# A change to a kernel

A Trainium2 kernel in Tile for eight cores. Each change is traced through the code before it is run; then its result is given, and at the end why.

## The inputs

From the reference program:

~~~python
D_MODEL = 1024
BATCH = 1
SEQ = 256
DEPTH = 1
D_RNN = 1024
RG_BLOCKS = 4
RG_BW = D_RNN // RG_BLOCKS
CONV_W = 4
RG_C = 8.0
N_HEADS = 16
N_KV = 4
HEAD_DIM = 64
HPG = N_HEADS // N_KV
CMP_LEN = 32
CMP_STRIDE = 16
CMP_HID = 256
SEL_LEN = 64
SEL_TOPN = 16
WINDOW = 512
Q_BLK = 64
D_FF = -(-8 * D_MODEL // (3 * 256)) * 256
EPS = 1e-6
FORCE_SCORE = 1e6
Q_W = N_HEADS * HEAD_DIM
KV_W = N_KV * HEAD_DIM
IN_SPLITS = (D_RNN, D_RNN, Q_W, KV_W, KV_W, KV_W, KV_W, KV_W, KV_W, 3 * N_HEADS, 2 * D_MODEL)
D_IN = sum(IN_SPLITS)
kernel_name = "hawk_nsa_parallel_gated_hybrid"
_drawn_inputs = setup_float32
def setup_float32(seed: int = 0) -> dict:
    key = jax.random.key(0)
    ks = jax.random.split(key, 32)
    f32 = jnp.float32
    L = DEPTH
    def nrm(k, shape, fan_in):
        return jax.random.normal(k, shape, f32) * (fan_in ** -0.5)
    a0 = jax.random.uniform(ks[8], (L, D_RNN), f32, 0.9, 0.999)
    return {
        "x": jax.random.normal(ks[0], (BATCH, SEQ, D_MODEL), f32),
        "norm1": 1.0 + 0.02 * jax.random.normal(ks[1], (L, D_MODEL), f32),
        "w_in": nrm(ks[2], (L, D_MODEL, D_IN), D_MODEL),
        "conv_w": nrm(ks[3], (L, CONV_W, D_RNN), CONV_W),
        "conv_b": 0.01 * jax.random.normal(ks[4], (L, D_RNN), f32),
        "rg_wa": nrm(ks[5], (L, RG_BLOCKS, RG_BW, RG_BW), RG_BW),
        "rg_ba": 0.01 * jax.random.normal(ks[6], (L, D_RNN), f32),
        "rg_wi": nrm(ks[7], (L, RG_BLOCKS, RG_BW, RG_BW), RG_BW),
        "rg_bi": 0.01 * jax.random.normal(ks[9], (L, D_RNN), f32),
        "rg_lambda": jnp.log(a0) - jnp.log1p(-a0),
        "q_norm": 1.0 + 0.02 * jax.random.normal(ks[10], (L, HEAD_DIM), f32),
        "k_norm": 1.0 + 0.02 * jax.random.normal(ks[11], (L, 3, HEAD_DIM), f32),
        "cmp_pos_k": 0.02 * jax.random.normal(ks[12], (L, CMP_LEN, HEAD_DIM), f32),
        "cmp_pos_v": 0.02 * jax.random.normal(ks[13], (L, CMP_LEN, HEAD_DIM), f32),
        "cmp_k_w1": nrm(ks[14], (L, CMP_LEN * HEAD_DIM, CMP_HID), CMP_LEN * HEAD_DIM),
        "cmp_k_w2": nrm(ks[15], (L, CMP_HID, HEAD_DIM), CMP_HID),
        "cmp_v_w1": nrm(ks[16], (L, CMP_LEN * HEAD_DIM, CMP_HID), CMP_LEN * HEAD_DIM),
        "cmp_v_w2": nrm(ks[17], (L, CMP_HID, HEAD_DIM), CMP_HID),
        "w_rg_out": nrm(ks[18], (L, D_RNN, D_MODEL), D_RNN),
        "w_nsa_out": nrm(ks[19], (L, Q_W, D_MODEL), Q_W),
        "w_o": nrm(ks[20], (L, D_MODEL, D_MODEL), D_MODEL),
        "norm2": 1.0 + 0.02 * jax.random.normal(ks[21], (L, D_MODEL), f32),
        "w_gate": nrm(ks[22], (L, D_MODEL, D_FF), D_MODEL),
        "w_up": nrm(ks[23], (L, D_MODEL, D_FF), D_MODEL),
        "w_down": nrm(ks[24], (L, D_FF, D_MODEL), D_FF),
    }
def setup_float32(seed=0):
    import zlib
    import numpy as np
    out = dict(_drawn_inputs(seed))
    spreads = {}
    factors = {'norm1': 6.776,
     'conv_b': 7.174,
     'rg_ba': 38.505,
     'rg_bi': 34.521,
     'q_norm': 8.0,
     'k_norm': 8.0,
     'cmp_pos_k': 41.208,
     'cmp_pos_v': 64.0,
     'norm2': 13.037}
    for name, (base, spread) in spreads.items():
        noise = np.random.default_rng([zlib.crc32(name.encode()), seed]).standard_normal(out[name].shape)
        drawn = base * np.exp(spread * noise) if base else spread * noise
        out[name] = __import__('jax').numpy.asarray(drawn.astype(out[name].dtype))
    for name, factor in factors.items():
        out[name] = (out[name] * factor).astype(out[name].dtype)
    return out
def setup_inputs():
    return {k: jnp.asarray(v).astype(jnp.bfloat16) for k, v in setup_float32(0).items()}
~~~

## The kernel

This version passes the check below. Parts that the changes do not touch are left out, as marked.

~~~python
# ... lines 1 to 3 stand in the diff
F32 = mybir.dt.float32
BF = mybir.dt.bfloat16
ALU = mybir.AluOpType
ACTF = mybir.ActivationFunctionType
AX = mybir.AxisListType
C8 = ("core_a", "core_b", "hbm")
C4 = ("core_a", "core_b")
GROUPS = [list(range(8))]
def input_shard_spec():
    return {
# ... lines 14 to 19 left out
        "rg_lambda": (None, C8),
# ... lines 21 to 24 left out
        "w_down": (None, C8, None),
    }
def kernel(tc, ins, outs):
# ... lines 28 to 37 stand in the diff
        tc.sbuf_pool(name="act", bufs=1) as act,
        tc.sbuf_pool(name="tmp", bufs=2) as tmp,
        tc.psum_pool(name="pa", bufs=2) as pool_a,
# ... lines 41 to 46 stand in the diff
            return pool.tile(shape, dt, name=name, tag=tag)
        xin = act.tile([128, 2, 1024], BF, name="xin")
        prow1 = cst.tile([8, 128], BF, name="prow1")
        prow = cst.tile([64, 128], BF, name="prow")
# ... lines 51 to 67 stand in the diff
        def warm(n, tag="r"):
            p = ps([128, 512], name="pwarm", tag=tag)
            for _ in range(n):
                T.matmul(p[:], lhsT=ones[:], rhs=wz[:], start=True, stop=True)
        preload(ACTF.Softplus, one1[:, 0:1], "dm0")
        for dst, src in ((prow[29:30, 0:64], ins["q_norm"][:, :]), (prow[29:30, 64:128], ins["q_norm"][:, :]),
                         (prow[30:31, :], ins["k_norm"][0, 1:3].rearrange("(o a) d -> o (a d)", o=1)),
                         (prow[31:32, 0:64], ins["k_norm"][:, 0]),
                         (prow[32:48, :], ins["cmp_pos_k"][0].rearrange("(j l) d -> j (l d)", l=2)),
                         (prow[48:64, :], ins["cmp_pos_v"][0].rearrange("(j l) d -> j (l d)", l=2)),
                         (prow[16:24, :], ins["conv_w"][0].rearrange("w (h p) -> (w h) p", p=128)),
                         (prow[24:26, :], ins["conv_b"][0].rearrange("(h p) -> h p", p=128)),
                         (prow[26:27, :], ins["rg_ba"][:, :]), (prow[27:28, :], ins["rg_bi"][:, :]),
                         (prow[8:16, :], ins["norm2"][0].rearrange("(k p) -> k p", p=128))):
            G.dma_start(out=dst, in_=src)
        wi = w_in.rearrange("(k p) n -> p k n", p=128)
        w_q = wts.tile([128, 8, 128], BF, name="w_q")
# ... lines 85 to 92 stand in the diff
        for dst, src in ((0, 2), (1, 4), (2, 3), (3, 5)):
            SP.dma_start(out=w_nat[:, :, dst * 64:(dst + 1) * 64],
# ... lines 95 to 101 stand in the diff
        SP.dma_start(out=w_c1[:, 0], in_=ins["cmp_k_w1"][0].rearrange("(j p) h -> p j h", p=128))
        SP.dma_start(out=w_c2[:, 0], in_=ins["cmp_k_w2"][0].rearrange("(j p) h -> p j h", p=128))
        SP.dma_start(out=w_rx[:], in_=wi[:, :, bass.ds(sp_grp * 256, 256)])
        SP.dma_start(out=w_a[:, 0], in_=ins["rg_wa"][0, 0].rearrange("(k p) n -> p k n", p=128))
        SP.dma_start(out=w_a[:, 1], in_=ins["rg_wi"][0, 0].rearrange("(k p) n -> p k n", p=128))
        SP.dma_start(out=w_c1[:, 1], in_=ins["cmp_v_w1"][0].rearrange("(j p) h -> p j h", p=128))
        SP.dma_start(out=w_c2[:, 1], in_=ins["cmp_v_w2"][0].rearrange("(j p) h -> p j h", p=128))
        SP.dma_start(out=w_ry[:], in_=wi[:, :, bass.ds(sp_pid * 128 + 1024, 128)])
        w_ro = wts.tile([128, 1024], BF, name="w_ro")
        SP.dma_start(out=w_ro[:], in_=ins["w_rg_out"][0])
        for m in range(2):
            SP.dma_start(out=w_mg[:, :, m, :], in_=wi[:, :, bass.ds(sp_pid * 128 + (4656 + 1024 * m), 128)])
# ... lines 114 to 120 stand in the diff
        SP.dma_start(out=w_o[:, 4:8], in_=ins["w_o"][0, 512:1024].rearrange("(k p) n -> p k n", p=128))
        w_g = wts.tile([128, 8, 352], BF, name="w_g")
        SP.dma_start(out=w_g[:], in_=ins["w_gate"][0].rearrange("(k p) n -> p k n", p=128))
        w_u = wts.tile([128, 8, 352], BF, name="w_u")
        SP.dma_start(out=w_u[:], in_=ins["w_up"][0].rearrange("(k p) n -> p k n", p=128))
        w_d = wts.tile([128, 3, 1024], BF, name="w_d")
        SP.dma_start(out=w_d[:, 0:2, :], in_=ins["w_down"][0, 0:256].rearrange("(k p) n -> p k n", p=128))
        SP.dma_start(out=w_d[0:96, 2, :], in_=ins["w_down"][0, 256:352])
# ... lines 129 to 132 left out
        perm = cst.tile([128, 128], BF, name="perm")
        V.tensor_copy(perm[:, 0:64], ident[:, 64:128])
        V.tensor_copy(perm[:, 64:128], ident[:, 0:64])
        bones = cst.tile([128, 2], BF, name="bones")
        V.memset(bones[:], 0.0)
        V.memset(bones[0:64, 0:1], 1.0)
# ... lines 139 to 144 stand in the diff
        par1 = cst.tile([128, 8], F32, name="par1")
        V.tensor_copy(par1[:], pps1[:])
# ... lines 147 to 163 stand in the diff
        V.tensor_scalar(out=ssx[:], in0=ssx[:], scalar1=1.0 / 1024, scalar2=1e-6, op0=ALU.mult, op1=ALU.add)
        rsx = act.tile([128, 2], F32, name="rsx")
# ... lines 166 to 171 stand in the diff
                T.matmul(p[:], lhsT=w(k), rhs=hT[:, k, :], start=(k == 0), stop=(k == 7 and not lo))
            if lo:
                for k in range(8):
# ... lines 175 to 210 stand in the diff
        cm01 = cst.tile([128, 2, 2, 15], F32, name="cm01")
        cmb = cst.tile([128, 2, 2, 15], F32, name="cmb")
        kcT = act.tile([128, 15], BF, name="kcT")
        vc = act.tile([128, 64], BF, name="vc")
        pcT = act.tile([128, 4, 128], BF, name="pcT")
        zx = act.tile([128, 2, 260], BF, name="zx")
        pcn = act.tile([128, 4, 16], BF, name="pcn")
# ... lines 218 to 227 stand in the diff
        S.copy(qz[64:128, 3, :], pq[64:128, :])
        rq = act.tile([128, 2, 2], F32, name="rq")
        rq0 = act.tile([128, 4], F32, name="rq0")
        def q_swap():
            pqs = ps([128, 256], name="pqs")
            T.matmul(pqs[:], lhsT=perm[:], rhs=qz[:, 0, :], start=True, stop=False)
# ... lines 234 to 239 stand in the diff
            for i in range(2):
                V.tensor_scalar(out=rq0[:, 2 * i:2 * i + 2], in0=prq[:, 2 * i:2 * i + 2], scalar1=1.0 / 64,
                                scalar2=eqk[:, i:i + 1], op0=ALU.mult, op1=ALU.add)
            G.tensor_tensor(out=rq[:].rearrange("p a b -> p (a b)"), in0=rq0[:], in1=mhalf[:, 0:4], op=ALU.pow)
# ... lines 244 to 247 left out
        rk = act.tile([128, 4], F32, name="rk")
        gt = act.tile([128, 2, 3, 2], F32, name="gt")
        pns = []
        def nat(i):
            p = ps([128, 304], name="pnat", tag="s")
            for k in range(8):
                T.matmul(p[:], lhsT=hT[:, k, i * 128:(i + 1) * 128], rhs=w_nat[:, k, :], start=(k == 0), stop=False)
# ... lines 255 to 260 stand in the diff
                             accum_out=ssk[:, 2 * i + a:2 * i + a + 1])
            V.tensor_scalar(out=ssk[:, 2 * i:2 * i + 2], in0=ssk[:, 2 * i:2 * i + 2], scalar1=1.0 / 64,
                            scalar2=eqk[:, i:i + 1], op0=ALU.mult, op1=ALU.add)
# ... lines 264 to 277 stand in the diff
                V.tensor_scalar(out=gt[:, i], in0=gth[:, i, :].rearrange("p (b h) -> p b h", b=3)[:, :, bass.ds(v_pid * 2, 2)],
                                scalar1=0.5, scalar2=0.5, op0=ALU.mult, op1=ALU.add)
        sums = act.tile([128, 2, 4], F32, name="sums")
        mx = act.tile([128, 2, 4], F32, name="mx")
        nb = act.tile([128, 2, 4], F32, name="nb")
        P0 = act.tile([128, 4, 128], BF, name="P0")
        P1 = act.tile([128, 4, 256], BF, name="P1")
        rs = act.tile([128, 2, 4], F32, name="rs")
        PT0 = act.tile([128, 4, 128], BF, name="PT0")
        PT1 = act.tile([128, 4, 2, 128], BF, name="PT1")
        sps = []
        def scores():
            s0 = ps([128, 4, 128], name="s0", tag="s")
            sps.append(s0)
# ... lines 292 to 317 stand in the diff
            V.reciprocal(rs[:, i, c0:c1], sums[:, i, c0:c1])
            V.tensor_tensor(out=rs[:, i, c0:c1].rearrange("p (h a) -> p h a", a=2), in0=rs[:, i, c0:c1].rearrange("p (h a) -> p h a", a=2),
                            in1=gt[:, i, 1:3, hs_[0]:hs_[-1] + 1].rearrange("p a h -> p h a"), op=ALU.mult)
            P = P0 if i == 0 else P1
            for c in range(c0, c1):
                V.tensor_scalar(out=P[:, c, :], in0=P[:, c, :], scalar1=rs[:, i, c:c + 1], scalar2=None, op0=ALU.mult)
        def ptrans(i, h):
            if i == 0:
                pt0 = ps([128, 4, 128], BF, name="pt0", tag="s")
                for c in range(4):
                    T.transpose(pt0[:, c, :], P0[:, c, :], ident[:])
                V.tensor_copy(PT0[:], pt0[:])
            else:
                pt1 = ps([128, 2, 2, 128], BF, name="pt1", tag="s")
# ... lines 332 to 338 stand in the diff
        tl = act.tile([128, 256], F32, name="tl")
        a2 = act.tile([128, 256], F32, name="a2")
        m2 = act.tile([128, 256], F32, name="m2")
        u = act.tile([128, 256], F32, name="u")
        hs = act.tile([128, 256], F32, name="hs")
# ... lines 344 to 357 stand in the diff
                T.matmul(p[:], lhsT=w_a[:, m, k, :], rhs=xr[:, k, :], start=(k == 0), stop=(k == 1))
            S.activation(out=thg[:, m, :], in_=p[:], func=ACTF.Tanh, scale=0.5, bias=hb[:, m:m + 1])
        def rg_a():
            S.activation(out=av[:], in_=thg[:, 0, :], func=ACTF.Exp, scale=sp4[:, 1:2], bias=sp4[:, 1:2])
# ... lines 362 to 367 stand in the diff
            S.activation(out=m2[:], in_=m2[:], func=ACTF.Sqrt)
            preload(ACTF.Exp, m2[:, 1:2], "dm2")
        def rg_scan():
            V.memset(m2[:, 0:1], 1.0)
            V.tensor_tensor(out=u[:], in0=u[:], in1=m2[:], op=ALU.mult)
            V.tensor_tensor_scan(out=hs[:], data0=av[:], data1=u[:], initial=0.0, op0=ALU.mult, op1=ALU.add)
# ... lines 374 to 385 left out
        def out_proj(w, act_in, dst, tags):
            for n2 in range(4):
                p = ps([128, 2, 256], name="po", tag=tags[n2])
                for n in range(2):
                    T.matmul(p[:, n, :], lhsT=w[:, (2 * n2 + n) * 128:(2 * n2 + n + 1) * 128], rhs=act_in, start=True, stop=True)
                if n2 % 2 == 0:
# ... lines 392 to 402 stand in the diff
        yb_r = act.tile([128, 8, 8, 32], BF, name="yb_r")
        cb = ps([128, 512], name="cb", tag="c")
# ... lines 405 to 408 left out
        hidx = act.tile([128, 2, 2, 15], F32, name="hidx")
        hid2 = act.tile([128, 2, 2, 15], F32, name="hid2")
# ... lines 411 to 415 left out
        st4 = act.tile([128, 4], F32, name="st4")
        st5 = act.tile([128, 4], F32, name="st5")
# ... lines 418 to 426 stand in the diff
        def cmp_hid(m):
            for c in range(2):
                for j in range(16):
                    T.matmul(hidps[:, m, c, :], lhsT=w_c1[:, m, j, c * 128:(c + 1) * 128], rhs=blk[:, m, j, :],
                             start=(j == 0), stop=(j == 15))
        def cmp_gelu(m):
            hx, h2_ = hidx[:, m], hid2[:, m]
# ... lines 434 to 439 stand in the diff
        def cmp_w2(m):
            for c in range(2):
# ... lines 442 to 448 stand in the diff
            V.tensor_scalar(out=kcn[0:15, :], in0=pc2[0:15, 0, :], scalar1=ssc[0:15, 1:2], scalar2=0.5, op0=ALU.mult, op1=ALU.mult)
        def cmp_s():
            T.matmul(pkt, lhsT=kcn[0:15, :], rhs=ident[0:15, 0:15], start=True, stop=True)
            V.tensor_scalar(out=kcT[0:64, :], in0=pkt, scalar1=gk[0:64, 1:2], scalar2=None, op0=ALU.mult)
            for i in range(2):
                for h in range(2):
                    T.matmul(sc[:, i, h, :], lhsT=qz[:, 2 * h, i * 128:(i + 1) * 128], rhs=kcT[:], start=True, stop=True)
        def b15(ap):
            return ap.unsqueeze(2).to_broadcast([128, 4, 15])
        def cmp_sm():
            V.tensor_tensor(out=e4[:], in0=sc.rearrange("p a b c -> p (a b) c"), in1=b15(rq[:].rearrange("p a b -> p (a b)")), op=ALU.mult)
            V.tensor_tensor(out=e4[:], in0=e4[:], in1=cmb[:].rearrange("p a b c -> p (a b) c"), op=ALU.add)
# ... lines 461 to 466 stand in the diff
            V.reciprocal(st5[:], st5[:])
            V.tensor_tensor(out=st5[:].rearrange("p (i h) -> p i h", i=2), in0=st5[:].rearrange("p (i h) -> p i h", i=2),
                            in1=gt[:, :, 0, :], op=ALU.mult)
            V.tensor_tensor(out=pcn[:, :, 0:15], in0=e4[:], in1=b15(st5[:]), op=ALU.mult)
        def cmp_pt():
            pct = ps([16, 4, 128], name="pct")
            for c in range(4):
                T.matmul(pct[:, c, :], lhsT=pcn[:, c, :], rhs=ident[:], start=True, stop=True)
            V.tensor_copy(pcT[0:16], pct[:])
        oT = act.tile([128, 256], BF, name="oT")
        ovs = []
        def pv_main():
            po = ps([128, 2, 128], name="pov")
            ovs.append(po)
            for h in range(2):
                r = slice(64 * h, 64 * h + 64)
                for a in range(2):
                    T.matmul(po[r, 0, :], lhsT=vN[:, 0, a * 64:(a + 1) * 64], rhs=PT0[:, 2 * h + a, :], start=(a == 0), stop=False)
                T.matmul(po[r, 0, :], lhsT=vc[:], rhs=pcT[:, h, :], start=False, stop=True)
                for a in range(2):
                    for b in range(2):
                        T.matmul(po[r, 1, :], lhsT=vN[:, b, a * 64:(a + 1) * 64], rhs=PT1[:, 2 * h + a, b, :],
                                 start=(a == 0 and b == 0), stop=False)
                T.matmul(po[r, 1, :], lhsT=vc[:], rhs=pcT[:, 2 + h, :], start=False, stop=True)
            V.tensor_copy(oT[:], po[:].rearrange("p a b -> p (a b)"))
        mgz = act.tile([128, 2, 256], F32, name="mgz")
        mgt = act.tile([128, 2, 256], BF, name="mgt")
        mg_r = act.tile([128, 8, 2, 32], BF, name="mg_r")
        def mg(m):
# ... lines 496 to 515 stand in the diff
                G.affine_select(out=cm01[:, i, h, :], in_=cm01[:, i, h, :], compare_op=ALU.is_ge, fill=0.0,
                                base=128 * i - 31, pattern=[[-16, 15]], channel_multiplier=1)
# ... lines 518 to 562 stand in the diff
                T.matmul(p[:], lhsT=ident[:], rhs=src[:, r].rearrange("p a b -> p (a b)"), start=(r == 0), stop=(r == 7))
            return p
        preload(ACTF.Sqrt, yb[:, 7, 255:256], "dm3")
# ... lines 566 to 568 left out
        p = sum8(ya_r, "a")
        V.scalar_tensor_tensor(out=t1[:], in0=mg_r[:, :, 0, :], scalar=1.0, in1=p[:].rearrange("p (a b) -> p a b", a=8),
                               op0=ALU.add, op1=ALU.mult)
        px1 = ps([128, 8, 32], name="px1", tag="s")
        warm(8)
        p = sum8(yb_r, "a")
        V.scalar_tensor_tensor(out=t2[:], in0=mg_r[:, :, 1, :], scalar=1.0, in1=p[:].rearrange("p (a b) -> p a b", a=8),
                               op0=ALU.add, op1=ALU.mult)
        V.tensor_tensor(out=tT[:], in0=t1[:], in1=t2[:], op=ALU.add)
        for n in range(8):
            T.matmul(px1[:, n, :], lhsT=xown[:, n * 128:(n + 1) * 128], rhs=ident2[:], start=True, stop=False)
            for k in range(8):
# ... lines 581 to 605 stand in the diff
            m = 128 if f < 2 else 96
            pg = ps([128, 256], name="pgt", tag="a")
            pu = ps([128, 256], name="put", tag="r")
            for w, pp in ((w_g, pg), (w_u, pu)):
                for k in range(8):
                    T.matmul(pp[0:m, :], lhsT=w[:, k, f * 128:f * 128 + m], rhs=h2r[:, k].rearrange("p a b -> p (a b)"),
                             start=(k == 0), stop=(k == 7))
            sg = tmp.tile([128, 256], F32, name="sg")
            su = tmp.tile([128, 256], F32, name="su")
            V.tensor_tensor(out=sg[0:m, :], in0=pg[0:m, :], in1=Rf[0:m, :], op=ALU.mult)
            S.activation(out=sg[0:m, :], in_=sg[0:m, :], func=ACTF.Silu)
# ... lines 617 to 625 stand in the diff
                for f in range(3):
                    m = 128 if f < 2 else 96
                    T.matmul(p[:], lhsT=ff[0:m, f, i * 128:(i + 1) * 128], rhs=w_d[0:m, f, n * 512:(n + 1) * 512],
                             start=(f == 0), stop=(f == 2))
                if n == 0:
# ... lines 631 to 637 stand in the diff
            T.matmul(pf[:], lhsT=x1c[:].rearrange("p a b -> p (a b)")[:, i * 128:(i + 1) * 128], rhs=ident[:],
                     start=True, stop=False)
# ... lines 640 to 644 stand in the diff
~~~

## The check

Each version is built for the chip and then run in the instruction-level simulator with its race detector on. The run must end, and the outputs must be finite and agree with the reference within bounds. A version can fail by a data race, a semaphore race, a deadlock, NaN or inf, wrong values, a read of memory that it has not written, or a refusal by the build. The simulator fills memory that was never written with NaN and refuses most reads of bytes that still belong to an earlier tile. Tile gives a tile its slot at its first write; tiles of one tag take their slots in the order in which the code first writes them, while other ready work may be reordered; a deadlock over slots is found when the kernel is built.

## Change 1, to the kernel above

~~~diff
--- before.py
+++ after.py
@@ -1,3 +1,4 @@
+import contextlib
 import concourse.bass as bass
 from concourse import mybir
 from concourse.masks import make_identity
@@ -28,10 +29,6 @@
     nc = tc.nc
     V, S, G, T, SP = nc.vector, nc.scalar, nc.gpsimd, nc.tensor, nc.sync
     x, w_in, out = ins["x"], ins["w_in"][0], outs[0]
-    sp_pid = SP.snap(SP.partition_id())
-    sp_grp = SP.snap(sp_pid // 2)
-    v_pid = V.snap(V.partition_id())
-    v_half = V.snap(v_pid % 2)
     with (
         tc.sbuf_pool(name="cst", bufs=1) as cst,
         tc.sbuf_pool(name="wts", bufs=1) as wts,
@@ -41,6 +38,8 @@
         tc.psum_pool(name="pb", bufs=3) as pool_s,
         tc.psum_pool(name="pr", bufs=2) as pool_r,
         tc.psum_pool(name="pc", bufs=1) as pool_c,
+        tc.manual_schedule(),
+        contextlib.ExitStack() as stack,
     ):
         def ps(shape, dt=F32, name="p", tag="a"):
             pool = {"a": pool_a, "s": pool_s, "r": pool_r, "c": pool_c}[tag]
@@ -51,17 +50,19 @@
         lamc = cst.tile([128, 1], BF, name="lamc")
         SP.dma_start(out=xin[:, 0], in_=x[0, 0:128])
         S.dma_start(out=xin[:, 1], in_=x[0, 128:256])
-        SP.dma_start(out=prow1[:], in_=ins["norm1"][0].rearrange("(k p) -> k p", p=128))
-        SP.dma_start(out=lamc[:], in_=ins["rg_lambda"][0].rearrange("(p o) -> p o", o=1))
+        S.dma_start(out=prow1[:], in_=ins["norm1"][0].rearrange("(k p) -> k p", p=128))
+        S.dma_start(out=lamc[:], in_=ins["rg_lambda"][0].rearrange("(p o) -> p o", o=1))
+        sp_pid = SP.snap(SP.partition_id())
+        sp_grp = SP.snap(sp_pid // 2)
         ident = cst.tile([128, 128], BF, name="ident")
         make_identity(nc, ident[:])
+        one1 = cst.tile([128, 2], F32, name="one1")
+        V.memset(one1[:], 1.0)
         V.memset(prow[:], 0.0)
         ones = cst.tile([128, 128], BF, name="ones")
         V.memset(ones[:], 1.0)
         wz = cst.tile([128, 512], BF, name="wz")
         V.memset(wz[:], 0.0)
-        one1 = cst.tile([128, 2], F32, name="one1")
-        V.memset(one1[:], 1.0)
         def preload(func, after, name):
             d = cst.tile([128, 1], F32, name=name)
             S.activation(out=d[:], in_=after, func=func, scale=0.0, bias=1.0)
@@ -85,8 +86,8 @@
         w_nat = wts.tile([128, 8, 304], BF, name="w_nat")
         w_rx = wts.tile([128, 8, 256], BF, name="w_rx")
         w_ry = wts.tile([128, 8, 128], BF, name="w_ry")
-        w_kc = wts.tile([128, 8, 2, 64], BF, name="w_kc")
-        w_vc = wts.tile([128, 8, 2, 64], BF, name="w_vc")
+        w_kc = wts.tile([128, 8, 64], BF, name="w_kc")
+        w_vc = wts.tile([128, 8, 64], BF, name="w_vc")
         w_mg = wts.tile([128, 8, 2, 128], BF, name="w_mg")
         KV0 = 3072
         SP.dma_start(out=w_q[:], in_=wi[:, :, bass.ds(sp_pid * 128 + 2048, 128)])
@@ -95,7 +96,7 @@
                          in_=wi[:, :, bass.ds(sp_grp * 64 + (KV0 + src * 256), 64)])
         SP.dma_start(out=w_nat[:, :, 256:304], in_=wi[:, :, 4608:4656])
         for wt, src in ((w_kc, 0), (w_vc, 1)):
-            SP.dma_start(out=wt[:, :, 0, :], in_=wi[:, :, bass.ds(sp_grp * 64 + (KV0 + src * 256), 64)])
+            SP.dma_start(out=wt[:], in_=wi[:, :, bass.ds(sp_grp * 64 + (KV0 + src * 256), 64)])
         w_c1 = wts.tile([128, 2, 16, 256], BF, name="w_c1")
         w_c2 = wts.tile([128, 2, 2, 64], BF, name="w_c2")
         w_a = wts.tile([128, 2, 2, 128], BF, name="w_a")
@@ -114,7 +115,7 @@
         w_no = wts.tile([128, 1024], BF, name="w_no")
         SP.dma_start(out=w_no[:], in_=ins["w_nsa_out"][0])
         xown = act.tile([128, 1024], BF, name="xown")
-        G.memset(xown[:], 0.0)
+        V.memset(xown[:], 0.0)
         SP.dma_start(out=xown[0:32, :], in_=x[0, bass.ds(sp_pid * 32, 32), :])
         w_o = wts.tile([128, 8, 1024], BF, name="w_o")
         SP.dma_start(out=w_o[:, 0:4], in_=ins["w_o"][0, 0:512].rearrange("(k p) n -> p k n", p=128))
@@ -139,6 +140,8 @@
         V.memset(bones[64:128, 1:2], 1.0)
         mask = cst.tile([128, 128], BF, name="mask")
         V.memset(mask[:], 0.0)
+        v_pid = V.snap(V.partition_id())
+        v_half = V.snap(v_pid % 2)
         warm(6)
         pps1 = ps([128, 8], BF, name="pps1")
         T.transpose(pps1[:], prow1[:], ident[0:8, 0:8])
@@ -147,17 +150,9 @@
         ssx = act.tile([128, 2], F32, name="ssx")
         sq = tmp.tile([128, 1024], BF, name="sq")
         S.activation(out=sq[:], in_=xin[:, 0, :], func=ACTF.Square, accum_out=ssx[:, 0:1])
-        hT = act.tile([128, 8, 256], BF, name="hT")
-        hL = act.tile([128, 8, 256], BF, name="hL")
-        pT = [ps([128, 4, 256], BF, name="pT", tag="s") for _ in range(2)]
-        for i in range(2):
-            for k in range(8):
-                T.transpose(pT[k // 4][:, k % 4, i * 128:(i + 1) * 128], xin[:, i, k * 128:(k + 1) * 128], ident[:])
-        for k in range(8):
-            if k % 2:
-                S.activation(out=hT[:, k, :], in_=pT[k // 4][:, k % 4, :], func=ACTF.Copy, scale=par1[:, k:k + 1])
-            else:
-                V.tensor_scalar(out=hT[:, k, :], in0=pT[k // 4][:, k % 4, :], scalar1=par1[:, k:k + 1], scalar2=None, op0=ALU.mult)
+        sp = cst.tile([128, 1], F32, name="sp")
+        S.activation(out=sp[:], in_=lamc[:], func=ACTF.Softplus, scale=-1.0)
+        preload(ACTF.Exp, sp[:], "dm1")
         sq = tmp.tile([128, 1024], BF, name="sq")
         V.tensor_tensor_reduce(out=sq[:], in0=xin[:, 1, :], in1=xin[:, 1, :], scale=1.0, scalar=0.0,
                                op0=ALU.mult, op1=ALU.add, accum_out=ssx[:, 1:2])
@@ -166,6 +161,12 @@
         G.tensor_tensor(out=rsx[:], in0=ssx[:], in1=mhalf[:, 0:2], op=ALU.pow)
         eqk = act.tile([128, 2], F32, name="eqk")
         V.tensor_scalar(out=eqk[:], in0=ssx[:], scalar1=1e-6, scalar2=None, op0=ALU.mult)
+        hT = act.tile([128, 8, 256], BF, name="hT")
+        hL = act.tile([128, 8, 256], BF, name="hL")
+        pT = [ps([128, 4, 256], BF, name="pT", tag="s") for _ in range(2)]
+        for i in range(2):
+            for k in range(8):
+                T.transpose(pT[k // 4][:, k % 4, i * 128:(i + 1) * 128], xin[:, i, k * 128:(k + 1) * 128], ident[:])
         def projT(w, name, lo=False, tag="a"):
             p = ps([128, 256], name=name, tag=tag)
             for k in range(8):
@@ -175,36 +176,20 @@
                     T.matmul(p[:], lhsT=w(k), rhs=hL[:, k, :], start=False, stop=(k == 7))
             return p
         for k in range(8):
+            S.activation(out=hT[:, k, :], in_=pT[k // 4][:, k % 4, :], func=ACTF.Copy, scale=par1[:, k:k + 1])
             V.scalar_tensor_tensor(out=hL[:, k, :], in0=pT[k // 4][:, k % 4, :], scalar=par1[:, k:k + 1], in1=hT[:, k, :],
                                    op0=ALU.mult, op1=ALU.subtract)
-        dg = act.tile([128, 2, 2, 128], BF, name="dg")
-        for i in range(2):
-            V.tensor_scalar(out=dg[:, 0, i, :], in0=ident[:], scalar1=rsx[:, i:i + 1], scalar2=None, op0=ALU.mult)
-            V.scalar_tensor_tensor(out=dg[:, 1, i, :], in0=ident[:], scalar=rsx[:, i:i + 1], in1=dg[:, 0, i, :],
-                                   op0=ALU.mult, op1=ALU.subtract)
-        hrs = act.tile([128, 2], F32, name="hrs")
-        V.tensor_scalar(out=hrs[:], in0=rsx[:], scalar1=0.5, scalar2=None, op0=ALU.mult)
         pq = projT(lambda k: w_q[:, k, :], "pq", lo=True)
-        pR = ps([128, 256], name="pR", tag="r")
-        for l in range(2):
-            T.matmul(pR[:], lhsT=ones[:], rhs=dg[:, l].rearrange("p a b -> p (a b)"), start=(l == 0), stop=(l == 1))
-        Rb = act.tile([128, 256], F32, name="Rb")
-        S.copy(Rb[:], pR[:])
-        sp = cst.tile([128, 1], F32, name="sp")
-        S.activation(out=sp[:], in_=lamc[:], func=ACTF.Softplus, scale=-1.0)
-        preload(ACTF.Exp, sp[:], "dm1")
-        pps = ps([128, 64], BF, name="pps", tag="r")
-        T.transpose(pps[:], prow[:], ident[0:64, 0:64])
-        par = cst.tile([128, 64], F32, name="par")
-        S.copy(par[:], pps[:])
-        gk = cst.tile([128, 2], F32, name="gk")
-        V.tensor_scalar(out=gk[:, 0:1], in0=par[:, 29:30], scalar1=par[:, 30:31], scalar2=0.125, op0=ALU.mult, op1=ALU.mult)
-        V.tensor_scalar(out=gk[:, 1:2], in0=par[:, 29:30], scalar1=par[:, 31:32], scalar2=0.125, op0=ALU.mult, op1=ALU.mult)
-        hb = cst.tile([128, 2], F32, name="hb")
-        V.tensor_scalar(out=hb[:], in0=par[:, 26:28], scalar1=0.5, scalar2=None, op0=ALU.mult)
         sp4 = cst.tile([128, 2], F32, name="sp4")
         V.tensor_scalar(out=sp4[:, 0:1], in0=sp[:], scalar1=4.0, scalar2=None, op0=ALU.mult)
         V.tensor_scalar(out=sp4[:, 1:2], in0=sp[:], scalar1=-4.0, scalar2=None, op0=ALU.mult)
+        hrs = act.tile([128, 2], F32, name="hrs")
+        V.tensor_scalar(out=hrs[:], in0=rsx[:], scalar1=0.5, scalar2=None, op0=ALU.mult)
+        dg = act.tile([128, 2, 2, 128], BF, name="dg")
+        Rb = act.tile([128, 256], F32, name="Rb")
+        par = cst.tile([128, 64], F32, name="par")
+        gk = cst.tile([128, 2], F32, name="gk")
+        hb = cst.tile([128, 2], F32, name="hb")
         cdiag = cst.tile([128, 8, 128], BF, name="cdiag")
         ident2 = cst.tile([128, 32], BF, name="ident2")
         g2h = cst.tile([128, 8], F32, name="g2h")
@@ -218,10 +203,23 @@
         blk = act.tile([128, 2, 16, 16], BF, name="blk")
         G.affine_select(out=mask[:], in_=mask[:], compare_op=ALU.is_ge, fill=-1e30, base=0,
                         pattern=[[-1, 128]], channel_multiplier=1)
-        for wt in (w_kc, w_vc):
-            G.tensor_copy(wt[:, :, 1, :], wt[:, :, 0, :])
-        for m in range(2):
-            G.tensor_copy(blk[:, m, :, 15], par[:, 32 + 16 * m:48 + 16 * m])
+        def params_pe():
+            pps = ps([128, 64], BF, name="pps", tag="r")
+            T.transpose(pps[:], prow[:], ident[0:64, 0:64])
+            S.copy(par[:], pps[:])
+        def params():
+            V.tensor_scalar(out=gk[:, 0:1], in0=par[:, 29:30], scalar1=par[:, 30:31], scalar2=0.125, op0=ALU.mult, op1=ALU.mult)
+            V.tensor_scalar(out=gk[:, 1:2], in0=par[:, 29:30], scalar1=par[:, 31:32], scalar2=0.125, op0=ALU.mult, op1=ALU.mult)
+            V.tensor_scalar(out=hb[:], in0=par[:, 26:28], scalar1=0.5, scalar2=None, op0=ALU.mult)
+        def diag_r():
+            for i in range(2):
+                V.tensor_scalar(out=dg[:, 0, i, :], in0=ident[:], scalar1=rsx[:, i:i + 1], scalar2=None, op0=ALU.mult)
+                V.scalar_tensor_tensor(out=dg[:, 1, i, :], in0=ident[:], scalar=rsx[:, i:i + 1], in1=dg[:, 0, i, :],
+                                       op0=ALU.mult, op1=ALU.subtract)
+            pR = ps([128, 256], name="pR", tag="r")
+            for l in range(2):
+                T.matmul(pR[:], lhsT=ones[:], rhs=dg[:, l].rearrange("p a b -> p (a b)"), start=(l == 0), stop=(l == 1))
+            S.copy(Rb[:], pR[:])
         qsq = act.tile([128, 256], BF, name="qsq")
         S.activation(out=qsq[:], in_=pq[:], func=ACTF.Square)
         V.tensor_copy(qz[0:64, 0, :], pq[0:64, :])
@@ -234,6 +232,7 @@
             T.matmul(pqs[:], lhsT=perm[:], rhs=qz[:, 3, :], start=False, stop=True)
             V.tensor_copy(qz[64:128, 1, :], pqs[64:128, :])
             S.copy(qz[0:64, 2, :], pqs[0:64, :])
+        def q_rms():
             prq = ps([128, 4], name="prq")
             for i in range(2):
                 T.matmul(prq[:, 2 * i:2 * i + 2], lhsT=qsq[:, i * 128:(i + 1) * 128], rhs=bones[:], start=True, stop=True)
@@ -255,6 +254,8 @@
             for k in range(8):
                 T.matmul(p[:, 0:128], lhsT=hL[:, k, i * 128:(i + 1) * 128], rhs=w_nat[:, k, 0:128], start=False, stop=(k == 7))
             pns.append(p)
+        def nat_ev(i):
+            p = pns[i]
             for a in range(2):
                 sk = tmp.tile([128, 64], BF, name="sk")
                 S.activation(out=sk[:], in_=p[:, a * 64:(a + 1) * 64], func=ACTF.Square,
@@ -264,14 +265,17 @@
             G.tensor_tensor(out=rk[:, 2 * i:2 * i + 2], in0=ssk[:, 2 * i:2 * i + 2], in1=mhalf[:, 0:2], op=ALU.pow)
             V.tensor_scalar(out=vN[:, i, :], in0=p[:, 128:256], scalar1=rsx[:, i:i + 1], scalar2=None, op0=ALU.mult)
             S.activation(out=gth[:, i, :], in_=p[:, 256:304], func=ACTF.Tanh, scale=hrs[:, i:i + 1])
-        def k_norm():
+        kns = []
+        def k_norm(i):
+            kn = tmp.tile([128, 128], BF, name="kn")
+            for a in range(2):
+                V.tensor_scalar(out=kn[:, a * 64:(a + 1) * 64], in0=pns[i][:, a * 64:(a + 1) * 64],
+                                scalar1=rk[:, 2 * i + a:2 * i + a + 1], scalar2=None, op0=ALU.mult)
+            kns.append(kn)
+        def k_trans():
             pk = ps([128, 256], BF, name="pk", tag="s")
             for i in range(2):
-                kn = tmp.tile([128, 128], BF, name="kn")
-                for a in range(2):
-                    V.tensor_scalar(out=kn[:, a * 64:(a + 1) * 64], in0=pns[i][:, a * 64:(a + 1) * 64],
-                                    scalar1=rk[:, 2 * i + a:2 * i + a + 1], scalar2=None, op0=ALU.mult)
-                T.transpose(pk[:, i * 128:(i + 1) * 128], kn[:], ident[:])
+                T.transpose(pk[:, i * 128:(i + 1) * 128], kns[i][:], ident[:])
             V.tensor_scalar(out=kT[:], in0=pk[:], scalar1=gk[:, 0:1], scalar2=None, op0=ALU.mult)
         def gates():
             for i in range(2):
@@ -292,26 +296,24 @@
             for c in range(4):
                 T.matmul(s0[:, c, :], lhsT=qz[:, c, 0:128], rhs=kT[:, 0:128], start=True, stop=False)
                 T.matmul(s0[:, c, :], lhsT=ident[:], rhs=mask[:], start=False, stop=True)
-            V.reduce_max(out=mx[:, 0, :], in_=s0[:], axis=AX.X)
             for h in range(2):
                 s = ps([128, 2, 256], name="s1", tag="s")
                 sps.append(s)
                 for a in range(2):
                     T.matmul(s[:, a, :], lhsT=qz[:, 2 * h + a, 128:256], rhs=kT[:], start=True, stop=False)
                     T.matmul(s[:, a, 128:256], lhsT=ident[:], rhs=mask[:], start=False, stop=True)
-        def softmax(i, h):
-            if i == 1:
-                V.reduce_max(out=mx[:, 1, 2 * h:2 * h + 2], in_=sps[1 + h][:], axis=AX.X)
-            hs_ = (0, 1) if i == 0 else (h,)
-            for g in hs_:
+        def smax(i, h):
+            V.reduce_max(out=mx[:, i, 2 * h:2 * h + (4 if i == 0 else 2)], in_=sps[i + h][:], axis=AX.X)
+            for g in ((0, 1) if i == 0 else (h,)):
                 V.tensor_scalar(out=nb[:, i, 2 * g:2 * g + 2], in0=mx[:, i, 2 * g:2 * g + 2], scalar1=rq[:, i, g:g + 1],
                                 scalar2=-1.0, op0=ALU.mult, op1=ALU.mult)
-                for a in range(2):
-                    c = 2 * g + a
-                    src = sps[0][:, c, :] if i == 0 else sps[1 + g][:, a, :]
-                    dst = P0[:, c, :] if i == 0 else P1[:, c, :]
-                    S.activation(out=dst, in_=src, func=ACTF.Exp, scale=rq[:, i, g:g + 1], bias=nb[:, i, c:c + 1],
-                                 accum_out=sums[:, i, c:c + 1])
+        def sexp(i, h):
+            for a in range(2):
+                c = 2 * h + a
+                src = sps[0][:, c, :] if i == 0 else sps[1 + h][:, a, :]
+                dst = P0[:, c, :] if i == 0 else P1[:, c, :]
+                S.activation(out=dst, in_=src, func=ACTF.Exp, scale=rq[:, i, h:h + 1], bias=nb[:, i, c:c + 1],
+                             accum_out=sums[:, i, c:c + 1])
         def pscale(i, h):
             hs_ = (0, 1) if i == 0 else (h,)
             c0, c1 = 2 * hs_[0], 2 * hs_[-1] + 2
@@ -332,7 +334,7 @@
                 for a in range(2):
                     for b in range(2):
                         T.transpose(pt1[:, a, b, :], P1[:, 2 * h + a, b * 128:(b + 1) * 128], ident[:])
-                S.copy(PT1[:, 2 * h:2 * h + 2], pt1[:])
+                V.tensor_copy(PT1[:, 2 * h:2 * h + 2], pt1[:])
         xr = act.tile([128, 2, 256], BF, name="xr")
         thg = act.tile([128, 2, 256], F32, name="thg")
         av = act.tile([128, 256], F32, name="av")
@@ -344,14 +346,18 @@
         zy = act.tile([128, 256], F32, name="zy")
         y2 = act.tile([128, 256], F32, name="y2")
         ua = act.tile([128, 256], BF, name="ua")
+        rxs = []
         def rg_x(hf):
             p = projT(lambda k: w_rx[:, k, hf * 128:(hf + 1) * 128], "prx", tag="r")
+            rxs.append(p)
+        def rg_zx(hf):
+            p = rxs[hf]
             V.tensor_tensor(out=zx[:, hf, 3:259], in0=p[:], in1=Rb[:], op=ALU.mult)
         def rg_conv(hf):
             pc = ps([128, 256], name="pc", tag="r")
             for j in range(4):
                 T.matmul(pc[:], lhsT=cdiag[:, 2 * j + hf, :], rhs=zx[:, hf, j:j + 256], start=(j == 0), stop=(j == 3))
-            S.activation(out=xr[:, hf, :], in_=pc[:], func=ACTF.Identity, bias=par[:, 24 + hf:25 + hf])
+            V.tensor_scalar(out=xr[:, hf, :], in0=pc[:], scalar1=par[:, 24 + hf:25 + hf], scalar2=None, op0=ALU.add)
         def rg_gate(m):
             p = ps([128, 256], name="pg", tag="r")
             for k in range(2):
@@ -362,6 +368,7 @@
             S.activation(out=tl[:], in_=thg[:, 0, :], func=ACTF.Tanh, scale=sp4[:, 0:1], bias=sp4[:, 0:1])
             V.tensor_tensor(out=a2[:], in0=av[:], in1=av[:], op=ALU.mult)
             V.scalar_tensor_tensor(out=m2[:], in0=a2[:], scalar=1.0, in1=tl[:], op0=ALU.add, op1=ALU.mult)
+        def rg_ui():
             V.scalar_tensor_tensor(out=u[:], in0=thg[:, 1, :], scalar=1.0,
                                    in1=xr[:, bass.ds(v_half, 1), :].rearrange("p o t -> p (o t)"), op0=ALU.add, op1=ALU.mult)
         def rg_sqrt():
@@ -392,11 +399,6 @@
                     V.tensor_copy(dst[:, 2 * n2:2 * n2 + 2, :], p[:])
                 else:
                     S.copy(dst[:, 2 * n2:2 * n2 + 2, :], p[:])
-        def xchg(dst, src, **pat):
-            with tc.collective(replica_groups=GROUPS, shared_outs=[dst], sems=1) as cc:
-                (recv,) = cc.sems
-                inc = cc.remote_dma_broadcast_einops(dst, src, remote_sem=recv, **pat)
-                cc.wait_inc(recv, inc, acquire=[dst])
         ya = act.tile([128, 8, 256], BF, name="ya")
         ya_r = act.tile([128, 8, 8, 32], BF, name="ya_r")
         yb = act.tile([128, 8, 256], BF, name="yb")
@@ -418,9 +420,13 @@
         def strided(ap, hf):
             a0 = ap[:, hf:hf + 1]
             return bass.AP(a0.tensor, a0.offset, [list(a0.ap[0]), [2, 16], [16, 15]])
+        cps = []
         def cmp_z(m):
             wt = (w_kc, w_vc)[m]
-            p = projT(lambda k: wt[:, k].rearrange("p a b -> p (a b)"), "pkc")
+            p = projT(lambda k: wt[:, k].unsqueeze(1).to_broadcast([128, 2, 64]), "pkc")
+            cps.append(p)
+        def cmp_blk(m):
+            p = cps[m]
             for hf in range(2):
                 r = slice(64 * hf, 64 * hf + 64)
                 V.tensor_tensor(out=blk[r, m, :, 0:15], in0=strided(p[r, :], hf), in1=strided(Rb[r, :], hf), op=ALU.mult)
@@ -434,6 +440,8 @@
             V.tensor_copy(hx, hidps[:, m, :, 15:16].to_broadcast([128, 2, 15]))
             V.tensor_tensor(out=hx, in0=hidps[:, m, :, 0:15], in1=hx, op=ALU.add)
             S.activation(out=h2_, in_=hx, func=ACTF.Square, scale=SQC)
+        def cmp_gelu2(m):
+            hx, h2_ = hidx[:, m], hid2[:, m]
             V.scalar_tensor_tensor(out=h2_, in0=h2_, scalar=1.0, in1=hx, op0=ALU.add, op1=ALU.mult)
             S.activation(out=h2_, in_=h2_, func=ACTF.Tanh, scale=GC)
             V.scalar_tensor_tensor(out=hidb[:, m], in0=h2_, scalar=1.0, in1=hx, op0=ALU.add, op1=ALU.mult)
@@ -442,7 +450,7 @@
                 T.matmul(pc2[0:15, m, :], lhsT=hidb[:, m, c, :], rhs=w_c2[:, m, c, :], start=(c == 0), stop=(c == 1))
             if m == 1:
                 V.tensor_scalar(out=vc[0:15, :], in0=pc2[0:15, 1, :], scalar1=0.5, scalar2=None, op0=ALU.mult)
-                return
+        def cmp_kn():
             S.activation(out=kcs[0:15, :], in_=pc2[0:15, 0, :], func=ACTF.Square, scale=0.5, accum_out=ssc[0:15, 0:1])
             V.tensor_scalar(out=ssc[0:15, 0:1], in0=ssc[0:15, 0:1], scalar1=1.0 / 64, scalar2=1e-6, op0=ALU.mult, op1=ALU.add)
             G.tensor_tensor(out=ssc[0:15, 1:2], in0=ssc[0:15, 0:1], in1=mhalf[0:15, 0:1], op=ALU.pow)
@@ -461,6 +469,7 @@
             V.reduce_max(out=st4[:], in_=e4[:], axis=AX.X)
             V.tensor_tensor(out=e4[:], in0=e4[:], in1=b15(st4[:]), op=ALU.subtract)
             S.activation(out=e4[:], in_=e4[:], func=ACTF.Exp)
+        def cmp_sm2():
             V.tensor_tensor(out=e4[:], in0=e4[:], in1=cm01[:].rearrange("p a b c -> p (a b) c"), op=ALU.mult)
             V.reduce_sum(out=st5[:], in_=e4[:], axis=AX.X)
             V.tensor_scalar(out=st5[:], in0=st5[:], scalar1=1e-30, scalar2=None, op0=ALU.max)
@@ -496,20 +505,44 @@
             p = projT(lambda k: w_mg[:, k, m, :], "pmg")
             V.tensor_tensor(out=mgz[:, m, :], in0=p[:], in1=Rb[:], op=ALU.mult)
             S.activation(out=mgt[:, m, :], in_=mgz[:, m, :], func=ACTF.Tanh, scale=0.5)
+        h2r = act.tile([128, 8, 8, 32], BF, name="h2r")
+        Rn = act.tile([128, 8, 32], F32, name="Rn")
+        x1c = act.tile([128, 8, 32], BF, name="x1c")
+        yd_r = [act.tile([128, 8, 128], BF, name=f"yd_r{i}") for i in range(2)]
+        fr = [act.tile([128, 8, 128], BF, name=f"fr{i}") for i in range(2)]
+        dsts = [ya_r, mg_r, yb_r, h2r, Rn, x1c, *yd_r, *fr]
+        cc = stack.enter_context(tc.collective(replica_groups=GROUPS, shared_outs=[d[:] for d in dsts], sems=len(dsts)))
+        def xchg(dst, src, **pat):
+            sem = cc.sems[[d is dst for d in dsts].index(True)]
+            inc = cc.remote_dma_broadcast_einops(dst[:], src, remote_sem=sem, **pat)
+            cc.wait_inc(sem, inc, acquire=[dst[:]])
         q_swap()
+        q_rms()
+        params_pe()
         nat(0)
+        nat_ev(0)
+        diag_r()
         nat(1)
+        params()
+        nat_ev(1)
+        G.memset(zx[:], 0.0)
+        for m in range(2):
+            G.tensor_copy(blk[:, m, :, 15], par[:, 32 + 16 * m:48 + 16 * m])
+        cmp_z(0)
+        cmp_z(1)
+        k_norm(0)
+        cmp_blk(0)
+        k_norm(1)
+        cmp_blk(1)
+        k_trans()
+        scores()
+        for r in (0, 2, 4, 6, 1, 3, 5, 7):
+            V.tensor_scalar(out=cdiag[:, r, :], in0=ident[:], scalar1=par[:, 16 + r:17 + r], scalar2=None, op0=ALU.mult)
         gates()
-        k_norm()
-        cmp_z(0)
-        scores()
         G.memset(kcT[:], 0.0)
         G.memset(vc[:], 0.0)
         G.memset(pcT[:], 0.0)
         G.memset(pcn[:], 0.0)
-        G.memset(zx[:], 0.0)
-        for r in range(8):
-            G.tensor_scalar(out=cdiag[:, r, :], in0=ident[:], scalar1=par[:, 16 + r:17 + r], scalar2=None, op0=ALU.mult)
         G.memset(cm01[:], 1.0)
         for i in range(2):
             for h in range(2):
@@ -518,45 +551,55 @@
         G.tensor_scalar(out=cmb[:], in0=cm01[:], scalar1=-1.0, scalar2=1e30, op0=ALU.add, op1=ALU.mult)
         G.tensor_scalar(out=ident2[:], in0=ident[:, 0:32], scalar1=2.0, scalar2=None, op0=ALU.mult)
         G.tensor_scalar(out=g2h[:], in0=par[:, 8:16], scalar1=0.5, scalar2=None, op0=ALU.mult)
-        softmax(0, 0)
-        cmp_z(1)
-        softmax(1, 0)
+        smax(0, 0)
+        sexp(0, 0)
         cmp_hid(0)
-        softmax(1, 1)
+        smax(1, 0)
+        sexp(0, 1)
+        smax(1, 1)
         cmp_gelu(0)
-        pscale(0, 0)
         rg_x(0)
-        ptrans(0, 0)
+        sexp(1, 0)
+        rg_zx(0)
+        cmp_gelu2(0)
         rg_x(1)
         cmp_w2(0)
+        cmp_kn()
+        rg_zx(1)
         rg_conv(0)
-        pscale(1, 0)
         rg_conv(1)
-        ptrans(1, 0)
+        sexp(1, 1)
+        pscale(0, 0)
+        ptrans(0, 0)
         cmp_s()
         rg_gate(0)
         rg_gate(1)
+        cmp_sm()
+        pscale(1, 0)
+        ptrans(1, 0)
         rg_a()
+        cmp_sm2()
         pscale(1, 1)
         ptrans(1, 1)
-        cmp_sm()
+        rg_ui()
+        rg_sqrt()
         cmp_hid(1)
         cmp_gelu(1)
+        cmp_pt()
         rg_y()
+        rg_scan()
+        cmp_gelu2(1)
         rg_y2()
-        rg_sqrt()
-        rg_scan()
-        cmp_pt()
         cmp_w2(1)
         rg_u()
         out_proj(w_ro, ua[:], ya, "rara")
-        xchg(ya_r[:], ya[:].rearrange("p n (s t) -> p n s t", s=8), rearrange="R p n S t -> S p R n t")
+        xchg(ya_r, ya[:].rearrange("p n (s t) -> p n s t", s=8), rearrange="R p n S t -> S p R n t")
+        pv_main()
         mg(0)
         mg(1)
-        xchg(mg_r[:], mgt[:].rearrange("p m (s t) -> p m s t", s=8), rearrange="R p m S t -> S p R m t")
-        pv_main()
         out_proj(w_no, oT[:], yb, "rsrs")
-        xchg(yb_r[:], yb[:].rearrange("p n (s t) -> p n s t", s=8), rearrange="R p n S t -> S p R n t")
+        xchg(mg_r, mgt[:].rearrange("p m (s t) -> p m s t", s=8), rearrange="R p m S t -> S p R m t")
+        xchg(yb_r, yb[:].rearrange("p n (s t) -> p n s t", s=8), rearrange="R p n S t -> S p R n t")
         def sum8(src, tag):
             p = ps([128, 256], name="psum8", tag=tag)
             for r in range(8):
@@ -581,25 +624,22 @@
                 T.matmul(px1[:, n, :], lhsT=w_o[:, k, n * 128:(n + 1) * 128], rhs=tT[:, k, :], start=False, stop=(k == 7))
         h2 = act.tile([128, 8, 32], BF, name="h2")
         V.tensor_tensor(out=h2[:], in0=px1[:], in1=g2h[:].unsqueeze(2).to_broadcast([128, 8, 32]), op=ALU.mult)
-        h2r = act.tile([128, 8, 8, 32], BF, name="h2r")
-        xchg(h2r[:], h2[:], repeat="R p k t -> S p k R t")
+        xchg(h2r, h2[:], repeat="R p k t -> S p k R t")
         x1q = act.tile([128, 8, 32], BF, name="x1q")
         S.activation(out=x1q[:], in_=px1[:], func=ACTF.Square, scale=0.5)
         pn2 = ps([128, 32], name="pn2", tag="a")
         for k in range(8):
             T.matmul(pn2[:], lhsT=ones[:], rhs=x1q[:, k, :], start=(k == 0), stop=(k == 7))
+        warm(8)
         r2 = act.tile([128, 2, 32], F32, name="r2")
         V.tensor_scalar(out=r2[:, 0, :], in0=pn2[:], scalar1=1.0 / 1024, scalar2=1e-6, op0=ALU.mult, op1=ALU.add)
         S.activation(out=r2[:, 0, :], in_=r2[:, 0, :], func=ACTF.Sqrt)
         preload(ACTF.Silu, r2[:, 0, 0:1], "dm4")
         V.reciprocal(r2[:, 1, :], r2[:, 0, :])
-        Rn = act.tile([128, 8, 32], F32, name="Rn")
-        xchg(Rn[:], r2[:, 1, :], repeat="R p t -> S p R t")
+        xchg(Rn, r2[:, 1, :], repeat="R p t -> S p R t")
         x1b = act.tile([128, 8, 32], BF, name="x1b")
         V.tensor_scalar(out=x1b[:], in0=px1[:], scalar1=0.5, scalar2=None, op0=ALU.mult)
-        x1c = act.tile([128, 8, 32], BF, name="x1c")
-        xchg(x1c[:], x1b[:], rearrange="R p S t -> S p R t")
-        warm(8)
+        xchg(x1c, x1b[:], rearrange="R p S t -> S p R t")
         ff = act.tile([128, 3, 256], BF, name="ff")
         Rf = Rn[:].rearrange("p a b -> p (a b)")
         for f in range(3):
@@ -617,9 +657,7 @@
             V.tensor_tensor(out=su[0:m, :], in0=pu[0:m, :], in1=Rf[0:m, :], op=ALU.mult)
             V.tensor_tensor(out=ff[0:m, f, :], in0=sg[0:m, :], in1=su[0:m, :], op=ALU.mult)
         yd = [act.tile([128, 1024], BF, name=f"yd{i}") for i in range(2)]
-        yd_r = [act.tile([128, 8, 128], BF, name=f"yd_r{i}") for i in range(2)]
         fo = [act.tile([128, 128], BF, name=f"fo{i}") for i in range(2)]
-        fr = [act.tile([128, 8, 128], BF, name=f"fr{i}") for i in range(2)]
         for i in range(2):
             for n in range(2):
                 p = ps([128, 512], name="pdn", tag="s")
@@ -631,7 +669,7 @@
                     V.tensor_copy(yd[i][:, 0:512], p[:])
                 else:
                     S.copy(yd[i][:, 512:1024], p[:])
-            xchg(yd_r[i][:], yd[i][:].rearrange("p (s c) -> p s c", s=8), rearrange="R p S c -> S p R c")
+            xchg(yd_r[i], yd[i][:].rearrange("p (s c) -> p s c", s=8), rearrange="R p S c -> S p R c")
         warm(6)
         for i in range(2):
             pf = ps([128, 128], name="pf", tag="a")
@@ -640,5 +678,5 @@
             for r in range(8):
                 T.matmul(pf[:], lhsT=ident[:], rhs=yd_r[i][:, r, :], start=False, stop=(r == 7))
             V.tensor_copy(fo[i][:], pf[:])
-            xchg(fr[i][:], fo[i][:], repeat="R p c -> S p R c")
+            xchg(fr[i], fo[i][:], repeat="R p c -> S p R c")
             (SP if i == 0 else S).dma_start(out=out[0, i * 128:(i + 1) * 128, :], in_=fr[i][:].rearrange("p a b -> p (a b)"))
~~~

### Trace

1. Hunks in the diff's order.
   - `contextlib` import. The four snaps move down. `tc.manual_schedule()` and an `ExitStack` join the `with`.
   - `prow1` and `lamc` loads move to S. `one1` is written earlier.
   - `w_kc`/`w_vc` shrink from [128,8,2,64] to [128,8,64], with one whole-tile DMA each.
   - `xown` memset moves from G to V. `v_pid`/`v_half` are snapped before `warm(6)`.
   - `sp` and the Exp preload move up. `hT`/`hL`/`pT` come after `rsx`; every `hT` slice is now written by S.
   - `params_pe`, `params` and `diag_r` become functions. `q_rms`, `nat_ev`, `k_norm(i)`, `k_trans`, `smax`, `sexp`, `rg_zx`, `rg_ui`, `cmp_blk`, `cmp_gelu2`, `cmp_kn` and `cmp_sm2` are split off.
   - The PT1 copy and the conv bias move to V; `cdiag` moves from G to V.
   - `cmp_z` passes a broadcast lhsT.
   - Ten exchange targets share one collective with ten semaphores.
   - The call order is rewritten, and one `warm(8)` moves.

2. Registers. `sp_pid` and `sp_grp` are set after the first `xin` load; their first printed use is `w_q`'s `bass.ds(sp_pid * 128 + 2048, 128)`, later on SP. `v_pid` is first used in `gates()` and `v_half` in `rg_ui()`, both called much later on V. Each register stays on the engine that snapped it.

3. Does a fixed order leave a slot waiting on a later instruction? Tag "s" has 3 slots.
   - First writes: pT0, pT1, pnat0, pnat1, pk, s0, s1, s1, pt0, pt1, pt1, then `out_proj`'s two, `px1` and the `pdn` tiles.
   - pnat1 takes pT0's slot; the `hT`/`hL` loop has read it already. pk takes pT1's, read by the same loop.
   - s0 takes pnat0's slot. Its last readers are `nat_ev(0)` and `k_norm(0)`, both called before `scores()`.
   - The first s1 takes pnat1's slot (`k_norm(1)` is earlier). The second takes pk's, read by the `kT` line in `k_trans`.
   - `ptrans(0, 0)` needs s0 back; `sexp(0, 0)` and `sexp(0, 1)` precede it. `ptrans(1, 0)` follows `sexp(1, 0)`, and `ptrans(1, 1)` follows `sexp(1, 1)`.
   Every release lies earlier in the code, so tag "s" has no cycle.

4. Tag "a", 2 slots: pps1, pq, pqs, prq, pkc0, pkc1.
   - pqs needs pps1, read into `par1`. prq needs pq, read by `qsq` and the `qz` copies. pkc0 needs pqs, whose copies lie in `q_swap`. pkc1 needs prq, read in `q_rms`.
   - pkc0 and pkc1 are held together until `cmp_blk(0)` and `cmp_blk(1)`, with no other "a" tile between.
   Tag "r", 2 slots: pps and pR are copied out inside their own functions. prx0 is read by `rg_zx(0)` and prx1 by `rg_zx(1)`, both before `rg_conv(0)`. pc0 and pc1 are read into `xr` before `rg_gate`. The body and tag of `rg_y` are left out. Eight banks in all (2+3+2+1), as before.

5. The tmp pool: `kns` holds two `kn` tiles until `k_trans`. `tmp` has `bufs=2` and no third `kn` is made. `sk` is not read after its activation. These fit.

6. Is anything read before it is written, now that order follows the calls?
   - `par`: `params_pe()` runs before `params()`, the `blk` column-15 copies, `cdiag` and `g2h`.
   - `Rb`: `diag_r()` precedes `cmp_blk`, `rg_zx` and `mg`.
   - `gk` precedes `k_trans`, and `hb` precedes `rg_gate`.
   - `zx`: `G.memset(zx[:], 0.0)` comes before `rg_zx(0)`, which writes columns 3 to 258.
   - `kcT`, `vc`, `pcT` and `pcn` are zeroed before `cmp_s`, `cmp_w2(1)`, `cmp_pt` and `cmp_sm2`. The zeros therefore land before the partial writes.
   - `cmb`, `cm01`: made on G before `cmp_sm` and `cmp_sm2`.
   - `rk` and `rsx` precede their users. `sp` is written before `sp4`.
   Every printed read has an earlier writer.

7. Softmax indices. `smax(0, 0)` reduces `sps[0]` into `mx[:, 0, 0:4]` and fills nb for g=0 and 1. `smax(1, 1)` uses `sps[2]` and `mx[:, 1, 2:4]`. `sexp(0, 1)` gives c = 2, 3 from `sps[0]`; `sexp(1, 1)` gives c = 2, 3 from `sps[2]`. `pscale(0, 0)` needs four sums, and both `sexp(0, ·)` calls are done. Same values as the old loop.

8. The bank `cb`, seen in `hidps`, `pc2`, `pkt` and `sc`, holds several groups. The Trainium skill states that a starting matmul clears the written bits of the whole bank over its quadrants. Could a second group open inside another? `cmp_hid` issues j = 0 to 15 contiguously per c, `cmp_w2` issues two per c, and the rest are single. On TensorE matmuls run in program order, so no group is cut; finished data keep their bytes. Sharing between PE and the readers stays inside one tile, which Tile serialises by bank.

9. Compression split. `cmp_w2(0)` no longer falls into the norm; `cmp_kn()` follows it and reads only `pc2[0:15, 0, :]`. The removed `return` guarded m = 1, which now simply ends. `cmp_gelu2(m)` rebinds `hx` and `h2_` to the same slices. Here the split changes placement alone.

10. The broadcast lhsT: `wt[:, k].unsqueeze(1).to_broadcast([128, 2, 64])` names the 64 columns twice, 128 stationary columns, as the old duplicated copy did. Partitions come from dim 0; the later dims are steps 0 and 1. The skill requires only element steps there, and reading an element twice is harmless. Other printed lhsT operands are flattened to two dims; whether the builder wants that here is not shown. The broadcast cannot be flattened into one step, so this is the new operand with the largest residual doubt.

11. Moved engine work. `V.tensor_copy(PT1…, pt1[:])` reads BF from PSUM into SBUF, legal for V. The conv bias is an add with a [128,1] scalar, the same mathematics. `cdiag` on V reads SBUF only. `hT` from S with Copy and a scale still gives the BF value that `hL` subtracts.

12. The exchanges. `dsts` has ten tiles, and each is passed to `xchg` once: ya_r, mg_r, yb_r, h2r, Rn, x1c, yd_r0, yd_r1, fr0, fr1. Lookup by `is` picks a distinct semaphore, so no wait can be met by another exchange's increments. Every core sends before it waits, in the same order, so no core waits on a send queued behind its own wait. No target has earlier contents or a reader before its `acquire`. The stack is the last `with` item and closes first, after the final output DMAs. No printed line uses a DMA transpose beside the remote writes.

13. Remaining places. `xown`: the V memset precedes the SP load into rows 0 to 31, and Tile orders the overlap. SBUF: `w_kc` and `w_vc` each drop by 1 KiB per partition, and the moved tiles are not new. The `warm(8)` after `pn2` allocates "r" and is never read.

14. Weighing. No certain fault follows from the printed lines. The riskiest new access is the zero-step lhsT in `cmp_z`, closed by its shape [128, 2, 64] giving the old 128 columns. After it comes the single long collective, closed by `cc.sems[[d is dst for d in dsts].index(True)]`. The left-out bodies around `rg_y` and the builder's handling of both constructs hold the residual risk. The forecast is a pass.

Verdict before the run: it passes the check (chance of passing: 75 in 100).

### Result

The version was refused by the build.

~~~text
AssertionError: matmul: the stationary operand (lhsT) lowers to [[512, 128], [0, 2], [1, 64]], which must be a [K, M] pattern with exactly one free dimension (got 3 dims including the partition dim); slice or rearrange lhsT so its free dims merge (the compiler back end: "RHS AP can only have one free dimension")
~~~

## Trying a fix

The build refuses a stationary operand that lowers to [[512, 128], [0, 2], [1, 64]]: 128 partitions with a row of 8 × 64 = 512 elements, then a repeat of 2 at step 0, then 64 columns. That is `wt[:, k].unsqueeze(1).to_broadcast([128, 2, 64])` in `cmp_z`, over the narrowed `w_kc`/`w_vc`. The old layout stored both copies, so its two dims merged into 128 unit steps; a step of 0 cannot merge with 64 columns of step 1, and exactly one free dimension is allowed. A repair has to fill both 64-partition halves of `pkc` with one-dimensional weights. Two groups of eight matmuls, one per half, each with `wt[:, k, :]`, do so and keep the narrow tiles and single loads; restoring the copies on `G` would undo the narrow tiles. No other printed `lhsT` has a repeat.

~~~diff
--- before.py
+++ after.py
@@ -424,5 +424,8 @@
         def cmp_z(m):
             wt = (w_kc, w_vc)[m]
-            p = projT(lambda k: wt[:, k].unsqueeze(1).to_broadcast([128, 2, 64]), "pkc")
+            p = ps([128, 256], name="pkc")
+            for r in (slice(0, 64), slice(64, 128)):
+                for k in range(8):
+                    T.matmul(p[r, :], lhsT=wt[:, k, :], rhs=hT[:, k, :], start=(k == 0), stop=(k == 7))
             cps.append(p)
         def cmp_blk(m):
~~~

Each weight slice now has one free dimension of 64, and both halves of `pkc` receive the same product as before. The two starts clear different quadrants, as in `pv_main`, which already writes halves at partitions 0 and 64. Tag "a" still gets one tile per call, and no SBUF is added; only 16 more matmuls appear. The main risk is a fault that the refusal hid, in the fixed order or the single collective with ten semaphores. Chance of passing: 77 in 100.

The patched version passed the check.

The run confirms that one free dimension per `lhsT` meets the build and that nothing else in the change fails the check; the patched version was not run on a chip. The patch cures the fault for the check, with both halves of `pkc` still filled. It keeps the narrow `w_kc` and `w_vc` and their single loads, and gives up the one 128-column group per `cmp_z` call. The printed lines show no other place to mend.

## Why change 1 failed

The deciding rule comes from the message: a stationary operand needs exactly one free dimension. Two free dims that each count more than 1 merge only if the outer step equals the run that the inner dim covers. Before the change the lines were protected by a real second copy, `G.tensor_copy(wt[:, :, 1, :], wt[:, :, 0, :])`, whose outer step equalled the inner run, and by `rearrange("p a b -> p (a b)")`.

On a chip. The build refuses this version, so no program exists and nothing reaches a chip.

The trace in hindsight. Step 10 reached the exact operand and closed it wrongly: "The skill requires only element steps there, and reading an element twice is harmless." The Trainium skill's page "SBUF — State Buffer" says how later dims are addressed; how many free dims a stationary operand may have is a separate rule, which the message gives. The step itself noted that the broadcast "cannot be flattened into one step" and that other printed `lhsT` operands are flattened, then left the matter as residual doubt. The removed `rearrange` was the printed sign that one free run was wanted. Step 14 repeats the error by counting columns: 128 columns is a size, not a number of dims.

Step 12 also argues that "Every core sends before it waits". By default `cc.wait_inc` executes nothing and holds no engine; this core's later accesses to the acquired buffers wait, so that argument is beside the point. Step 8 miscounts when it says that `cmp_w2` "issues two per c": the loop issues one matmul per c, with `start=(c == 0), stop=(c == 1)`, so each call is one group of two. The step's conclusion that no group is cut still holds.

To carry over. When a change replaces a materialised copy by a broadcast view in a matmul's `lhsT`, write out its [step, count] pairs and check that the free dims merge into one; a step of 0 over a run of 64 does not.
